# A change to a kernel

A Trainium2 kernel in Tile for eight cores. Each change is traced through the code before it is run; then its result is given, and at the end why.

## The inputs

From the reference program:

~~~python
D_MODEL = 1024
BATCH = 1
SEQ = 1024
DEPTH = 1
CHUNK = 64
D_MIX = D_MODEL
POOL_W = D_MIX // 2
POOL_WINDOWS = (2, 4, 8, 16)
N_POOL = len(POOL_WINDOWS)
POOL_GROUP = POOL_W // N_POOL
ATT_W = D_MIX - POOL_W
N_HEADS = 8
HEAD_DIM = ATT_W // N_HEADS
LEFT_CHUNKS = 8
BAND = (LEFT_CHUNKS + 1) * CHUNK
MAX_REL = 128
N_REL = 2 * MAX_REL + 1
D_FF = 2816
CONV_K = 3
PLE_DIM = 256
IN_COLS = POOL_W + 3 * ATT_W
EPS = 1e-6
kernel_name = "hybrid_pool_chunkattn_convffn_ple"
_drawn_inputs = setup_float32
def setup_float32(seed: int = 0) -> dict:
    key = jax.random.key(0)
    ks = jax.random.split(key, 20)
    f32 = jnp.float32
    nrm = lambda k, shape, s: (jax.random.normal(k, shape, f32) * s).astype(f32)
    return {
        "x": nrm(ks[0], (BATCH, SEQ, D_MODEL), 1.0),
        "p": nrm(ks[1], (DEPTH, BATCH, SEQ, PLE_DIM), 1.0),
        "norm_mix_g": 1.0 + nrm(ks[2], (DEPTH, D_MODEL), 0.02),
        "w_in": nrm(ks[3], (DEPTH, D_MODEL, IN_COLS), D_MODEL ** -0.5),
        "pool_w": nrm(ks[4], (DEPTH, N_POOL, POOL_GROUP, POOL_GROUP), POOL_GROUP ** -0.5),
        "pool_b": nrm(ks[5], (DEPTH, POOL_W), 0.01),
        "pool_scale": 1.0 + nrm(ks[6], (DEPTH, POOL_W), 0.1),
        "rel_bias": nrm(ks[7], (DEPTH, N_HEADS, N_REL), 0.5),
        "w_out": nrm(ks[8], (DEPTH, D_MIX, D_MODEL), 0.5 * D_MIX ** -0.5),
        "norm_ffn_g": 1.0 + nrm(ks[9], (DEPTH, D_MODEL), 0.02),
        "w_up": nrm(ks[10], (DEPTH, D_MODEL, 2 * D_FF), D_MODEL ** -0.5),
        "conv_w": nrm(ks[11], (DEPTH, CONV_K, D_FF), CONV_K ** -0.5),
        "conv_b": nrm(ks[12], (DEPTH, D_FF), 0.01),
        "w_down": nrm(ks[13], (DEPTH, D_FF, D_MODEL), 0.5 * D_FF ** -0.5),
        "norm_ple_g": 1.0 + nrm(ks[14], (DEPTH, D_MODEL), 0.02),
        "w_ple_gate": nrm(ks[15], (DEPTH, D_MODEL, D_MODEL), D_MODEL ** -0.5),
        "b_ple_gate": nrm(ks[16], (DEPTH, D_MODEL), 0.01),
        "w_ple": nrm(ks[17], (DEPTH, PLE_DIM, D_MODEL), 0.5 * PLE_DIM ** -0.5),
        "final_g": 1.0 + nrm(ks[18], (D_MODEL,), 0.02),
    }
def setup_float32(seed=0):
    import zlib
    import numpy as np
    out = dict(_drawn_inputs(seed))
    spreads = {}
    factors = {'norm_mix_g': 8.0,
     'pool_b': 42.288,
     'rel_bias': 3.711,
     'norm_ffn_g': 6.795,
     'conv_b': 39.396,
     'norm_ple_g': 64.0,
     'b_ple_gate': 64.0,
     'final_g': 8.423,
     'p': 2.801,
     'w_ple_gate': 4.211,
     'w_ple': 2.81}
    for name, (base, spread) in spreads.items():
        noise = np.random.default_rng([zlib.crc32(name.encode()), seed]).standard_normal(out[name].shape)
        drawn = base * np.exp(spread * noise) if base else spread * noise
        out[name] = __import__('jax').numpy.asarray(drawn.astype(out[name].dtype))
    for name, factor in factors.items():
        out[name] = (out[name] * factor).astype(out[name].dtype)
    return out
def setup_inputs():
    return {k: jnp.asarray(v).astype(jnp.bfloat16) for k, v in setup_float32(0).items()}
~~~

## The kernel

This version passes the check below.

~~~python
import numpy as np
import ml_dtypes
import concourse.bass as bass
import concourse.tile as tile
from concourse import mybir
BF = mybir.dt.bfloat16
FP = mybir.dt.float16
F32 = mybir.dt.float32
I32 = mybir.dt.int32
ACT = mybir.ActivationFunctionType
ALU = mybir.AluOpType
AX = mybir.AxisListType
EPS = 1e-6
SYNC = mybir.DependencyInfo(mybir.DependencyClass.Sync, mybir.DependencyReason.DATA)
NEG = -1e30
WINDOWS = (2, 4, 8, 16)
def input_shard_spec():
    c8 = ("core_a", "core_b", "hbm")
    return {
        "rel_bias": (None, c8, None),
        "conv_w": (None, None, c8),
        "conv_b": (None, c8),
    }
def _pool_tables():
    tab = np.zeros((8, 128, 3, 128), np.float32)
    tp = np.arange(128)[:, None]
    t = np.arange(128)[None, :]
    for r in range(8):
        win = WINDOWS[r // 2]
        inside = (tp <= t) & (tp > t - win)
        eye = (tp == t).astype(np.float32)
        tab[r, :, 0] = inside / win - eye
        tab[r, :, 1] = ((tp - 128) > t - win) / win
        tab[r, :, 2] = inside / np.minimum(t + 1, win) - eye
    return tab.reshape(8, 128, 384).astype(ml_dtypes.bfloat16)
def _consts():
    c = np.zeros((128, 3, 128), np.float32)
    c[:, 0] = np.eye(128)
    c[:, 1] = np.eye(128)[::-1]
    c[:, 2] = 1.0
    return c.reshape(128, 384).astype(ml_dtypes.bfloat16)
def _aug():
    a = np.zeros((4, 1024), np.float32)
    half = (np.arange(1024) % 128) >= 64
    a[0] = 1.0
    a[1] = np.where(half, -60000.0, 0.0)
    a[2] = 1.0
    a[3] = np.where(half, 0.0, 60000.0)
    return a.astype(np.float16)
def kernel(tc, ins, outs):
    nc = tc.nc
    out = outs[0]
    tab_d = nc.inline_tensor(_pool_tables(), name="pool_tab")
    const_d = nc.inline_tensor(_consts(), name="const_tab")
    aug_d = nc.inline_tensor(_aug(), name="aug_tab")
    ext_d = nc.dram_tensor("ext_bias", [1, 512], BF)
    pid = nc.sync.partition_id()
    me = bass.ds(pid, 1)
    pid2 = nc.scalar.partition_id()
    DMA = nc.sync.dma_start
    DMA2 = nc.scalar.dma_start
    DMA3 = nc.gpsimd.dma_start
    with (
        tc.sbuf_pool(name="sb", bufs=1) as sb,
        tc.sbuf_pool(name="w2", bufs=2) as w2,
        tc.psum_pool(name="pp", bufs=1) as pp,
    ):
        n_ps = [0]
        def ps(shape, dt=F32):
            n_ps[0] += 1
            return pp.tile(shape, dt, name=f"ps{n_ps[0]}", tag="ps", bufs=4)
        def psS(shape, dt=F32):
            n_ps[0] += 1
            return pp.tile(shape, dt, name=f"psS{n_ps[0]}", tag="S", bufs=2)
        big = sb.tile([128, 8192], BF, name="big")
        bigxv = big[:].bitcast(FP).rearrange("p (h k r i) -> p h k r i", h=2, r=8, k=8)
        bigv = big[:].rearrange("p (h k r i) -> p h k r i", h=2, r=8, k=8)
        xnTo = sb.tile([128, 2, 8, 64], FP, name="xnTo")
        msend = [sb.tile([128, 8, 64], BF, name=f"msend{h}") for h in range(2)]
        mrecv = [sb.tile([128, 8, 64], BF, name=f"mrecv{h}") for h in range(2)]
        hn = [sb.tile([128, 8, 64], BF, name=f"hn{h}") for h in range(2)]
        gsend = [[sb.tile([128, 8, 64], BF, name=f"gsend{h}{j}") for j in range(3)] for h in range(2)]
        grecv = [[sb.tile([128, 8, 64], BF, name=f"grecv{h}{j}") for j in range(3)] for h in range(2)]
        otok = sb.tile([128, 1024], BF, name="otok")
        FN = (128, 128, 96)
        shared = [big[:]] + [m[:] for m in mrecv] + [g[:] for hh in grecv for g in hh]
        with (
            tc.collective(replica_groups=[list(range(8))], shared_outs=shared, sems=20) as cc,
            tc.manual_schedule(),
        ):
            sems = list(cc.sems)
            si = 0
            def after(dma, ins):
                tc.add_manual_dep(dma.ins, ins.ins.name, SYNC, reason="load_order")
                return dma
            def send_all(dst, src, pat):
                nonlocal si
                n = cc.remote_dma_broadcast_einops(dst, src, remote_sem=sems[si], repeat=pat)
                cc.wait_inc(sems[si], n, acquire=[dst])
                si += 1
            def a2a(dst, src):
                nonlocal si
                n = cc.remote_dma_broadcast_einops(dst, src, remote_sem=sems[si], rearrange="R p S i -> S p R i")
                cc.wait_inc(sems[si], n, acquire=[dst])
                si += 1
            def rsqrt(dst, src, x, t):
                nc.vector.tensor_scalar(x, src, 1.0 / 1024, EPS, ALU.mult, ALU.add)
                nc.vector.tensor_scalar(dst.bitcast(I32), x.bitcast(I32), -0.5, float(0x5F3759DF), ALU.mult, ALU.add)
                for _ in range(2):
                    nc.vector.scalar_tensor_tensor(t, dst, -0.5, dst, ALU.mult, ALU.mult)
                    nc.vector.tensor_tensor(t, t, x, ALU.mult)
                    nc.vector.scalar_tensor_tensor(dst, t, 1.5, dst, ALU.add, ALU.mult)
            C3 = 0.375**0.5
            def rsqrt3(dst, src, x, t):
                nc.vector.tensor_scalar(x, src, 1.0 / 1024, EPS, ALU.mult, ALU.add)
                nc.vector.tensor_scalar(dst.bitcast(I32), x.bitcast(I32), -0.5, float(0x5F3759DF), ALU.mult, ALU.add)
                nc.vector.scalar_tensor_tensor(t, dst, C3, dst, ALU.mult, ALU.mult)
                nc.vector.tensor_tensor(t, t, x, ALU.mult)
                nc.vector.scalar_tensor_tensor(t, t, -10.0 / 3.0 * C3, t, ALU.add, ALU.mult)
                nc.vector.scalar_tensor_tensor(dst, t, 1.875, dst, ALU.add, ALU.mult)
            def bc(col, n=64):
                return col.unsqueeze(2).to_broadcast([128, col.shape[-1], n])
            warm = sb.tile([128, 2], F32, name="warm")
            nc.vector.memset(warm[:], 0.0)
            wz = w2.tile([128, 640], BF, name="wz", tag="PT")
            nc.vector.memset(wz[:], 0.0)
            nc.scalar.activation(warm[:, 0:1], warm[:, 1:2], ACT.Exp)
            def warm_pe(n):
                z = ps([128, 512])
                for _ in range(n):
                    nc.tensor.matmul(z[:], lhsT=wz[:, 0:128], rhs=wz[:, 0:512], start=True, stop=True)
            cst = sb.tile([128, 384], BF, name="cst")
            DMA2(cst[:], const_d[:])
            ident, anti, ones = cst[:, 0:128], cst[:, 128:256], cst[:, 256:384]
            x_own = sb.tile([128, 1024], BF, name="x_own")
            xv = ins["x"][0].rearrange("(h r t) d -> h r t d", h=2, r=8)
            DMA(x_own[0:64, :], xv[0, me].rearrange("o t d -> (o t) d"))
            DMA2(x_own[64:128, :], xv[1, bass.ds(pid2, 1)].rearrange("o t d -> (o t) d"))
            prm = sb.tile([8, 128], BF, name="prm")
            DMA2(prm[:], ins["norm_mix_g"].rearrange("o (k c) -> (o k) c", c=128))
            prmb = sb.tile([8, 128], BF, name="prmb")
            prmc = sb.tile([32, 128], BF, name="prmc")
            cvr = sb.tile([4, 352], BF, name="cvr")
            wqk = sb.tile([128, 8, 128], BF, name="wqk")
            wvu = sb.tile([128, 8, 128], BF, name="wvu")
            wi = ins["w_in"][0].rearrange("(k p) c -> p k c", p=128)
            def load_in(dst, base, eng=DMA, p=pid):
                return eng(dst, wi[:, :, bass.ds(p * 64 + base, 64)])
            load_in(wqk[:, :, 0:64], 512)
            pw = sb.tile([128, 4, 128], BF, name="pw")
            DMA(pw[:], ins["pool_w"][0].rearrange("g c d -> c g d"))
            woa = sb.tile([128, 4, 1024], BF, name="woa", tag="w8a")
            wov = ins["w_out"][0, 0:512].rearrange("(g p) d -> p g d", p=128)
            DMA(woa[:, 0:2], wov[:, 0:2])
            DMA(woa[:, 2:4], wov[:, 2:4])
            load_in(wqk[:, :, 64:128], 1024)
            ltab = sb.tile([128, 3, 128], BF, name="ltab")
            H = sb.tile([128, 2, 128], BF, name="H")
            hsrc = ext_d[0:1, 0:256]
            rsrc = ins["rel_bias"][0, :, 1:2]
            QT = sb.tile([128, 1024], FP, name="QT")
            KTn = sb.tile([128, 1024], FP, name="KTn")
            KTf = sb.tile([128, 1024], FP, name="KTf", tag="ktf")
            sc = sb.tile([128, 1], BF, name="sc")
            gts = sb.tile([128, 3, 1032], BF, name="gts")
            nc.gpsimd.memset(sc[:], 1.0)
            nc.gpsimd.memset(QT[64:128, :], 0.0)
            nc.gpsimd.memset(KTf[64:128, :], 0.0)
            DMA3(QT[64:66, :], aug_d[0:2, :])
            DMA3(KTf[64:66, :], aug_d[2:4, :])
            DMA3(sc[64:65, 0:1], ins["rel_bias"][0, :, 256:257])
            nc.gpsimd.memset(KTn[64:128, :], 0.0)
            nc.gpsimd.memset(gts[:, :, 0:8], 0.0)
            nc.gpsimd.tensor_scalar(QT[64:66, :], QT[64:66, :], sc[64:66, 0:1], None, ALU.mult)
            warm_pe(12)
            sqx = w2.tile([128, 1024], BF, name="sqx", tag="ct")
            ss = sb.tile([128, 2], F32, name="ss")
            nc.scalar.activation(sqx[:, 0:512], x_own[:, 0:512], ACT.Square, accum_out=ss[:, 0:1])
            nc.vector.scalar_tensor_tensor(sqx[:, 512:1024], x_own[:, 512:1024], 1.0, x_own[:, 512:1024], ALU.mult, ALU.mult, accum_out=ss[:, 1:2])
            DMA2(ext_d[0:1, 0:128], ins["rel_bias"][0, :, 129:257])
            rb = ins["rel_bias"][0, :, 256:257]
            DMA2(ext_d[0:1, 128:256].unsqueeze(2), bass.AP(tensor=rb.tensor, offset=rb.offset, ap=[[1, 1], [0, 128], [1, 1]]))
            DMA2(prmb[0:4, :], ins["pool_b"].rearrange("o (k c) -> (o k) c", c=128))
            DMA2(prmb[4:8, :], ins["pool_scale"].rearrange("o (k c) -> (o k) c", c=128))
            DMA(H[:, 0, :], bass.AP(tensor=hsrc.tensor, offset=0, ap=[[1, 128], [1, 128]]))
            DMA2(H[:, 1, :], bass.AP(tensor=rsrc.tensor, offset=rsrc.offset, ap=[[1, 128], [1, 128]]))
            rst1 = sb.tile([128, 1], F32, name="rst1")
            rsx1 = sb.tile([128, 1], F32, name="rsx1")
            rstd1 = sb.tile([128, 1], F32, name="rstd1")
            rstt1 = sb.tile([128, 1], F32, name="rstt1")
            nc.vector.tensor_tensor(rst1[:], ss[:, 0:1], ss[:, 1:2], ALU.add)
            identf = sb.tile([128, 128], FP, name="identf")
            nc.vector.tensor_copy(identf[:], ident)
            rsqrt(rstd1[:], rst1[:], rsx1[:], rstt1[:])
            xT = ps([128, 8, 128], BF)
            for k in range(8):
                nc.tensor.transpose(xT[:, k, :], x_own[:, 128 * k : 128 * k + 128], ident)
            prmT = sb.tile([128, 64], F32, name="prmT")
            tpg = ps([128, 64], BF)
            nc.tensor.transpose(tpg[:, 0:8], prm[:], ident[0:8, 0:8])
            nc.scalar.copy(prmT[:, 0:8], tpg[:, 0:8])
            gmix, pb, psc = prmT[:, 0:8], prmT[:, 8:12], prmT[:, 12:16]
            gffn, gple, gfin = prmT[:, 16:24], prmT[:, 24:32], prmT[:, 32:40]
            tpp = psS([128, 4, 128], BF)
            for g in range(4):
                nc.tensor.transpose(tpp[:, g, :], pw[:, g, :], ident)
            warm_pe(2)
            xn = sb.tile([128, 1024], FP, name="xn")
            tx = []
            for q in range(2):
                if q == 0:
                    nc.vector.tensor_scalar(xn[:, 0:512], x_own[:, 0:512], rstd1[:, 0:1], None, ALU.mult)
                else:
                    nc.scalar.activation(xn[:, 512:1024], x_own[:, 512:1024], ACT.Copy, scale=rstd1[:, 0:1])
                tp = ps([128, 4, 128], FP)
                tx.append(tp)
                for k in range(4):
                    nc.tensor.transpose(tp[:, k, :], xn[:, 128 * (4 * q + k) : 128 * (4 * q + k) + 128], identf[:])
            def gather_xn(h):
                ws = []
                for q in range(2):
                    ws += [0]
                    ws[q] = nc.vector.tensor_tensor(xnTo[:, h, 4 * q : 4 * q + 4, :], tx[q][:, :, 64 * h : 64 * h + 64], bc(gmix[:, 4 * q : 4 * q + 4]), ALU.mult)
                send_all(bigxv[:, h], xnTo[:, h], "R p k i -> S p k R i")
                return ws[h]
            tpq = psS([128, 64], BF)
            nc.tensor.transpose(tpq[:, 0:8], prmb[:], ident[0:8, 0:8])
            nc.scalar.copy(prmT[:, 8:16], tpq[:, 0:8])
            w = gather_xn(0)
            after(load_in(wvu[:, :, 0:64], 0), w)
            after(load_in(wvu[:, :, 64:128], 1536, DMA2, pid2), w)
            DMA(ltab[:].rearrange("p a b -> p (a b)"), tab_d[me].rearrange("o p f -> (o p) f"))
            bs = sb.tile([128, 4], BF, name="bs")
            nc.vector.tensor_tensor(bs[:], pb, psc, ALU.mult)
            pwT = sb.tile([128, 4, 128], BF, name="pwT")
            nc.vector.tensor_tensor(pwT[:], tpp[:], bc(psc, 128), ALU.mult)
            w = gather_xn(1)
            wtmp = sb.tile([128, 4, 1024], BF, name="wtmp", tag="w8b")
            Wc = sb.tile([128, 8, 1024], BF, name="Wc")
            after(DMA(Wc[64:128], ins["w_out"][0, 512:1024].rearrange("(r p) d -> p r d", p=64)), w)
            Wcv = Wc[:].rearrange("p (g s) d -> p g s d", s=2)
            for g in range(4):
                for e in range(2):
                    pm = ps([128, 512])
                    nc.tensor.matmul(pm[:], lhsT=pwT[:, g, :], rhs=woa[:, g, 512 * e : 512 * e + 512], start=True, stop=True)
                    if e == 0:
                        nc.scalar.copy(wtmp[:, g, 0:512], pm[:])
                    else:
                        nc.vector.tensor_copy(wtmp[:, g, 512:1024], pm[:])
            DMA(Wcv[0:64, :, 0, :], wtmp[0:64])
            DMA(Wcv[0:64, :, 1, :], wtmp[64:128])
            nc.gpsimd.memset(H[0:64, 1, 0:64], NEG)
            xTc = sb.tile([128, 2, 8, 64], F32, name="xTc")
            cbias = sb.tile([128, 8], F32, name="cbias")
            def bias_mm():
                pc = ps([128, 8])
                for o in range(8):
                    for g in range(4):
                        nc.tensor.matmul(pc[:, o : o + 1], lhsT=woa[:, g, 128 * o : 128 * o + 128], rhs=bs[:, g : g + 1], start=(g == 0), stop=(g == 3))
                nc.vector.tensor_copy(cbias[:], pc[:])
            def residual(h):
                nc.vector.tensor_tensor(xTc[:, h], xT[:, :, 64 * h : 64 * h + 64], bc(cbias[:]), ALU.add)
            vu = sb.tile([128, 8, 128], BF, name="vu")
            def qk_mm(h):
                pq = ps([128, 512])
                for k in range(8):
                    nc.tensor.matmul(pq[:], lhsT=wqk[:, k, :], rhs=bigxv[:, h, k], start=(k == 0), stop=(k == 7))
                return pq
            def qk_out(h, pq):
                cols = slice(512 * h, 512 * h + 512)
                nc.vector.tensor_scalar(QT[0:64, cols], pq[0:64, :], 0.125, None, ALU.mult)
                nc.scalar.copy(KTn[0:64, cols], pq[64:128, :])
                nc.gpsimd.tensor_copy(KTf[0:64, cols], KTn[0:64, cols])
            def vu_mm(h):
                pvu = ps([128, 4, 128])
                for t in range(4):
                    for k in range(8):
                        nc.tensor.matmul(pvu[:, t, :], lhsT=bigxv[:, h, k, 2 * t : 2 * t + 2, :].rearrange("p r i -> p (r i)"), rhs=wvu[:, k, :], start=(k == 0), stop=(k == 7))
                return pvu
            def vu_out(h, pvu):
                nc.vector.tensor_copy(vu[:, 4 * h : 4 * h + 4, :], pvu[:])
            st = [dict() for _ in range(8)]
            def scores(t):
                b0 = max(0, 4 - t)
                q = slice(128 * t, 128 * t + 128)
                S = psS([128, 1024])
                st[t].update(S=S, b0=b0, n=640 - 128 * b0)
                for b in range(b0, 5):
                    kb = t - 4 + b
                    ks = slice(128 * kb, 128 * kb + 128)
                    o = S[:, 128 * b : 128 * b + 128]
                    if b == 0:
                        nc.tensor.matmul(o, lhsT=QT[:, q], rhs=KTf[:, ks], start=True, stop=True)
                    elif b < 3:
                        nc.tensor.matmul(o, lhsT=QT[0:65, q], rhs=KTf[0:65, ks], start=True, stop=True)
                    else:
                        nc.tensor.matmul(o, lhsT=QT[:, q], rhs=KTn[:, ks], start=True, stop=False)
                        nc.tensor.matmul(o, lhsT=H[:, b - 3, :], rhs=anti, start=False, stop=True)
            def soft_exp(t):
                d = st[t]
                Sv = d["S"][:, 128 * d["b0"] : 640]
                nm = w2.tile([128, 1], F32, name="nm", tag="nm", bufs=3)
                nc.vector.tensor_reduce(nm[:], Sv, AX.X, ALU.max, negate=True)
                d["P"] = w2.tile([128, 640], BF, name="P", tag="P", bufs=3)
                d["sm"] = w2.tile([128, 1], F32, name="sm", tag="sm", bufs=3)
                nc.scalar.activation(d["P"][:, : d["n"]], Sv, ACT.Exp, bias=nm[:, 0:1], accum_out=d["sm"][:, 0:1])
            def soft_norm(t):
                d = st[t]
                rs = w2.tile([128, 1], F32, name="rs", tag="rs")
                nc.vector.reciprocal(rs[:], d["sm"][:])
                nc.vector.tensor_scalar(d["P"][:, : d["n"]], d["P"][:, : d["n"]], rs[:, 0:1], None, ALU.mult)
            def flip(t):
                d = st[t]
                n = d["n"]
                pt = ps([128, 640], BF)
                PT = w2.tile([128, 640], BF, name="PT", tag="PT")
                d["PT"] = PT
                for b in range(n // 128):
                    nc.tensor.transpose(pt[:, 128 * b : 128 * b + 128], d["P"][:, 128 * b : 128 * b + 128], ident)
                d["cp"] = (pt, PT, n)
            def flip_copy(t):
                pt, PT, n = st[t]["cp"]
                if t % 2 == 0 or t == 7:
                    nc.scalar.copy(PT[:, :n], pt[:, :n])
                else:
                    nc.vector.tensor_copy(PT[:, :n], pt[:, :n])
            def values(t):
                d = st[t]
                nb = d["n"] // 128
                po = ps([128, 128])
                d["po"] = po
                nc.tensor.matmul(po[0:64, :], lhsT=vu[:, t, 0:64], rhs=ltab[:, 2 if t == 0 else 0, :], start=True, stop=(t == 0))
                if t > 0:
                    nc.tensor.matmul(po[0:64, :], lhsT=vu[:, t - 1, 0:64], rhs=ltab[:, 1, :], start=False, stop=True)
                for b in range(nb):
                    nc.tensor.matmul(po[64:128, :], lhsT=vu[:, t - nb + 1 + b, 64:128], rhs=d["PT"][:, 128 * b : 128 * b + 128], start=(b == 0), stop=(b == nb - 1))
            def values_out(t):
                h, tt = divmod(t, 4)
                return nc.vector.tensor_copy(msend[h][:, 2 * tt : 2 * tt + 2, :].rearrange("p s i -> p (s i)"), st[t]["po"][:])
            mx = [dict(), dict()]
            def mix_mm(h, os):
                if "pm" not in mx[h]:
                    mx[h]["pm"] = ps([128, 8, 64])
                pm = mx[h]["pm"]
                for o in os:
                    for r in range(8):
                        nc.tensor.matmul(pm[:, o, :], lhsT=Wc[:, r, 128 * o : 128 * o + 128], rhs=mrecv[h][:, r, :], start=(r == 0), stop=(r == 7))
            def mix_res(h):
                hr = sb.tile([128, 8, 64], F32, name=f"hr{h}")
                mx[h]["hr"] = hr
                nc.vector.tensor_tensor(hr[:], mx[h]["pm"][:], xTc[:, h], ALU.add)
                sq = w2.tile([128, 8, 64], BF, name="sq", tag="sq")
                mx[h]["sq"] = sq
                nc.scalar.activation(sq[:], hr[:], ACT.Square)
                hg = w2.tile([128, 8, 64], F32, name="hg", tag="th", bufs=1)
                mx[h]["hg"] = hg
                nc.gpsimd.tensor_tensor(hg[:], hr[:], bc(gffn), ALU.mult)
            def mix_sum(h):
                pn = ps([128, 64])
                mx[h]["pn"] = pn
                for k in range(8):
                    nc.tensor.matmul(pn[:], lhsT=ones, rhs=mx[h]["sq"][:, k, :], start=(k == 0), stop=(k == 7))
            def mix_norm(h):
                x = w2.tile([128, 64], F32, name="rsx", tag="rsx")
                t = w2.tile([128, 64], F32, name="rst", tag="rst")
                rstd = w2.tile([128, 64], F32, name="rstd", tag="rstd")
                rsqrt3(rstd[:], mx[h]["pn"][:], x[:], t[:])
                nc.vector.tensor_tensor(hn[h][:], mx[h]["hg"][:], rstd[:].unsqueeze(1).to_broadcast([128, 8, 64]), ALU.mult)
                send_all(bigv[:, h], hn[h][:], "R p k i -> S p k R i")
            wple = sb.tile([128, 2, 1024], BF, name="wple")
            p_own = sb.tile([128, 256], BF, name="p_own")
            pT = sb.tile([128, 2, 128], BF, name="pT")
            pl = sb.tile([128, 2, 8, 64], F32, name="pl")
            def ple_t():
                tp = ps([128, 2, 128], BF)
                for k in range(2):
                    nc.tensor.transpose(tp[:, k, :], p_own[:, 128 * k : 128 * k + 128], ident)
                nc.vector.tensor_copy(pT[:], tp[:])
            def ple_mm(h):
                pm = ps([128, 8, 64])
                for o in range(8):
                    for k in range(2):
                        nc.tensor.matmul(pm[:, o, :], lhsT=wple[:, k, 128 * o : 128 * o + 128], rhs=pT[:, k, 64 * h : 64 * h + 64], start=(k == 0), stop=(k == 1))
                nc.scalar.mul(pl[:, h], pm[:], 0.5)
            wg = sb.tile([128, 8, 352], BF, name="wg")
            wv = sb.tile([128, 8, 352], BF, name="wv")
            wu = ins["w_up"][0].rearrange("(k p) f -> p k f", p=128)
            wd = sb.tile([128, 8, 3, 1024], BF, name="wd")
            wds = ins["w_down"][0].rearrange("(r f) d -> f r d", r=8)
            wpg = [None, None]
            pv = ins["p"][0, 0].rearrange("(h r t) d -> h r t d", h=2, r=8)
            def load_up():
                for h in range(2):
                    DMA(p_own[64 * h : 64 * h + 64, :], pv[h, me].rearrange("o t d -> (o t) d"))
                DMA(wple[:], ins["w_ple"][0].rearrange("(k p) d -> p k d", p=128))
                DMA(wg[:], wu[:, :, bass.ds(pid * 352, 352)])
                DMA(wv[:], wu[:, :, bass.ds(pid * 352 + 2816, 352)])
            def load_wd(i, ins_):
                j, rr = divmod(i, 2)
                after(DMA(wd[0 : FN[j], 4 * rr : 4 * rr + 4, j, :], wds[128 * j : 128 * j + FN[j], 4 * rr : 4 * rr + 4, :]), ins_)
            def load_gate(i, ins_):
                wpg[i] = sb.tile([128, 4, 1024], BF, name=f"wpg{i}", tag=("w8a", "w8b")[i])
                after(DMA(wpg[i][:], ins["w_ple_gate"][0, 512 * i : 512 * i + 512].rearrange("(k p) d -> p k d", p=128)), ins_)
            q0 = qk_mm(0)
            qk_out(0, q0)
            bias_mm()
            scores(0)
            scores(1)
            soft_exp(0)
            soft_exp(1)
            v0 = vu_mm(0)
            residual(0)
            soft_norm(0)
            vu_out(0, v0)
            soft_norm(1)
            scores(2)
            q1 = qk_mm(1)
            soft_exp(2)
            flip(0)
            qk_out(1, q1)
            flip_copy(0)
            scores(3)
            flip(1)
            flip_copy(1)
            soft_exp(3)
            soft_norm(2)
            v1 = vu_mm(1)
            values(0)
            vu_out(1, v1)
            values_out(0)
            residual(1)
            scores(4)
            load_up()
            for i, n in enumerate(["norm_ffn_g", "norm_ple_g"]):
                DMA2(prmc[8 * i : 8 * i + 8, :], ins[n].rearrange("o (k c) -> (o k) c", c=128))
            DMA2(prmc[16:24, :], ins["final_g"].rearrange("(k c) -> k c", c=128))
            DMA2(cvr[0:3, :], ins["conv_w"][0])
            DMA2(cvr[3:4, :], ins["conv_b"][:])
            tpr = ps([128, 64], BF)
            cvT = sb.tile([128, 3, 4], F32, name="cvT")
            tpc = ps([128, 3, 4], BF)
            dg = sb.tile([128, 8, 128], BF, name="dg")
            for i in range(2, 8):
                flip(i)
                if i + 2 < 8:
                    soft_exp(i + 2)
                if i + 1 < 8:
                    soft_norm(i + 1)
                if i + 3 < 8:
                    scores(i + 3)
                flip_copy(i)
                values(i - 1)
                if i == 6:
                    mix_res(0)
                if i == 7:
                    mix_sum(0)
                values_out(i - 1)
                if i == 4:
                    a2a(mrecv[0][:], msend[0][:])
                    ple_t()
                if i == 3:
                    nc.tensor.transpose(tpr[:, 0:24], prmc[0:24, :], ident[0:24, 0:24])
                    nc.vector.tensor_copy(prmT[:, 16:40], tpr[:, 0:24])
                    for j in range(3):
                        nc.tensor.transpose(tpc[0 : FN[j], j, :], cvr[0:4, 128 * j : 128 * j + FN[j]], ident[0:4, 0:4])
                    nc.vector.tensor_copy(cvT[:, 0:2], tpc[:, 0:2])
                    nc.vector.tensor_copy(cvT[0:96, 2], tpc[0:96, 2])
                if i == 5:
                    mix_mm(0, range(8))
            values(7)
            values_out(7)
            a2a(mrecv[1][:], msend[1][:])
            mix_norm(0)
            nc.scalar.activation(warm[:, 0:1], warm[:, 1:2], ACT.Gelu)
            ple_mm(0)
            ple_mm(1)
            mix_mm(1, range(8))
            mix_res(1)
            mix_sum(1)
            mix_norm(1)
            nc.gpsimd.tensor_tensor(dg[:], ident.unsqueeze(1).to_broadcast([128, 8, 128]), bc(gfin, 128), ALU.mult)
            def up(h, j):
                f = FN[j]
                pu = psS([128, 2, 512])
                for e, w in enumerate((wg, wv)):
                    for k in range(8):
                        nc.tensor.matmul(pu[0:f, e, :], lhsT=w[:, k, 128 * j : 128 * j + f], rhs=bigv[:, h, k], start=(k == 0), stop=(k == 7))
                o = 8 + 512 * h
                ev = nc.scalar.copy(gts[0:f, j, o : o + 512], pu[0:f, 0, :])
                ct = w2.tile([128, 512], F32, name="ct", tag="ct")
                nc.scalar.activation(ct[0:f], pu[0:f, 0, :], ACT.Identity, bias=cvT[0:f, j, 3:4], scale=cvT[0:f, j, 2:3])
                nc.vector.scalar_tensor_tensor(ct[0:f], gts[0:f, j, o - 1 : o + 511], cvT[0:f, j, 1:2], ct[0:f], ALU.mult, ALU.add)
                nc.vector.scalar_tensor_tensor(ct[0:f], gts[0:f, j, o - 2 : o + 510], cvT[0:f, j, 0:1], ct[0:f], ALU.mult, ALU.add)
                ge = w2.tile([128, 512], F32, name="ge", tag="ge")
                nc.scalar.activation(ge[0:f], ct[0:f], ACT.Gelu)
                nc.vector.tensor_tensor(gsend[h][j][0:f].rearrange("p s i -> p (s i)"), ge[0:f], pu[0:f, 1, :], ALU.mult)
                a2a(grecv[h][j][0:f], gsend[h][j][0:f])
                return ev
            bgz = None
            for h in range(2):
                for j in range(3):
                    ev = up(h, j)
                    i = 3 * h + j
                    if i == 0:
                        load_wd(0, ev)
                        load_wd(1, ev)
                        load_wd(2, ev)
                        bgz = sb.tile([128, 1024], BF, name="bgz", tag="ktf")
                        nc.gpsimd.memset(bgz[:], 0.0)
                    elif i < 4:
                        load_wd(i + 2, ev)
                        if i == 1:
                            DMA(bgz[0:1, :], ins["b_ple_gate"][:])
                    else:
                        load_gate(i - 4, ev)
            dn = [dict(), dict()]
            def down_mm(h, j, os):
                if "pd" not in dn[h]:
                    dn[h]["pd"] = ps([128, 8, 64])
                pd = dn[h]["pd"]
                f = FN[j]
                for o in os:
                    for r in range(8):
                        nc.tensor.matmul(
                            pd[:, o, :],
                            lhsT=wd[0:f, r, j, 128 * o : 128 * o + 128],
                            rhs=grecv[h][j][0:f, r, :],
                            start=(j == 0 and o == 0 and r == 0),
                            stop=(j == 2 and o == 7 and r == 7),
                            skip_group_check=True,
                        )
            HALF = (slice(0, 4), slice(4, 8))
            def down_out(h):
                h2 = sb.tile([128, 8, 64], F32, name=f"h2{h}")
                sq = w2.tile([128, 8, 64], BF, name="sq", tag="sq")
                hp = w2.tile([128, 8, 64], BF, name="hp", tag="hp")
                dn[h].update(h2=h2, sq=sq, hp=hp)
                for c in HALF:
                    nc.vector.tensor_tensor(h2[:, c], dn[h]["pd"][:, c], mx[h]["hr"][:, c], ALU.add)
                    nc.scalar.activation(sq[:, c], h2[:, c], ACT.Square)
                for c in HALF:
                    nc.vector.tensor_tensor(hp[:, c], h2[:, c], bc(gple[:, c]), ALU.mult)
            def down_norm(h):
                pn = ps([128, 64])
                for k in range(8):
                    nc.tensor.matmul(pn[:], lhsT=ones, rhs=dn[h]["sq"][:, k, :], start=(k == 0), stop=(k == 7))
                x = w2.tile([128, 64], F32, name="rsx", tag="rsx")
                t = w2.tile([128, 64], F32, name="rst", tag="rst")
                rstd = w2.tile([128, 64], F32, name="rstd", tag="rstd")
                rsqrt3(rstd[:], pn[:], x[:], t[:])
                sd = w2.tile([128, 64], BF, name="sd", tag="sd")
                nc.vector.tensor_tensor(sd[:], x[:], rstd[:], ALU.mult)
                dn[h].update(rstd=rstd, sd=sd)
            def gate_mm(h, kh, oh):
                if "pg" not in dn[h]:
                    dn[h]["pg"] = [ps([128, 4, 64]) for _ in range(2)]
                pg = dn[h]["pg"][oh]
                for o in range(4):
                    for k in range(4):
                        oc = 128 * (4 * oh + o)
                        nc.tensor.matmul(pg[:, o, :], lhsT=wpg[kh][:, k, oc : oc + 128], rhs=dn[h]["hp"][:, 4 * kh + k, :], start=(kh == 0 and o == 0 and k == 0), stop=False, skip_group_check=True)
            def gate_bias(h, oh):
                for o in range(4):
                    oc = 128 * (4 * oh + o)
                    nc.tensor.matmul(dn[h]["pg"][oh][:, o, :], lhsT=bgz[:, oc : oc + 128], rhs=dn[h]["sd"][:], start=False, stop=(o == 3), skip_group_check=True)
            def gate_elem(h):
                d = dn[h]
                z = w2.tile([128, 8, 64], F32, name="th", tag="th", bufs=1)
                hb = w2.tile([128, 8, 64], BF, name="hb", tag="hb")
                sq = w2.tile([128, 8, 64], BF, name="sq", tag="sq")
                d.update(hb=hb, sqf=sq)
                for oh, c in enumerate(HALF):
                    nc.vector.tensor_tensor(z[:, c], d["pg"][oh][:], d["rstd"][:].unsqueeze(1).to_broadcast([128, 4, 64]), ALU.mult)
                    nc.scalar.activation(z[:, c], z[:, c], ACT.Tanh, scale=0.5)
                for oh, c in enumerate(HALF):
                    nc.vector.scalar_tensor_tensor(z[:, c], z[:, c], 1.0, pl[:, h, c], ALU.add, ALU.mult)
                    nc.vector.tensor_tensor(hb[:, c], d["h2"][:, c], z[:, c], ALU.add)
                    nc.scalar.activation(sq[:, c], hb[:, c], ACT.Square)
            def gate_fin(h, pieces):
                d = dn[h]
                sl = slice(64 * h, 64 * h + 64)
                pn = ps([128, 1])
                po = [ps([128, 512]) for _ in range(2)]
                for k in range(8):
                    nc.tensor.matmul(po[k // 4][sl, 128 * (k % 4) : 128 * (k % 4) + 128], lhsT=d["hb"][:, k, :], rhs=dg[:, k, :], start=True, stop=True)
                for k in range(8):
                    nc.tensor.matmul(pn[sl, :], lhsT=d["sqf"][:, k, :], rhs=ones[:, 0:1], start=(k == 0), stop=(k == 7))
                rf = sb.tile([128, 1], F32, name=f"rf{h}")
                xs = sb.tile([128, 1], F32, name=f"xs{h}")
                ts_ = sb.tile([128, 1], F32, name=f"ts{h}")
                rsqrt3(rf[sl], pn[sl, :], xs[sl], ts_[sl])
                nc.scalar.activation(otok[sl, 0:512], po[0][sl, :], ACT.Copy, scale=rf[sl, 0:1])
                if h == 0:
                    nc.scalar.activation(otok[sl, 512:1024], po[1][sl, :], ACT.Copy, scale=rf[sl, 0:1])
                else:
                    nc.vector.tensor_scalar(otok[sl, 512:1024], po[1][sl, :], rf[sl, 0:1], None, ALU.mult)
                fin = big[:].rearrange("p (r d) -> p r d", r=8)
                ov = out[0].rearrange("(h r t) d -> h t r d", h=2, r=8)
                w = 1024 // pieces
                for c in range(pieces):
                    cs = slice(w * c, w * c + w)
                    send_all(fin[sl, :, cs], otok[sl, cs], "R p d -> S p R d")
                for c in range(pieces):
                    cs = slice(w * c, w * c + w)
                    DMA(ov[h][:, :, cs], fin[sl, :, cs])
            O8 = range(8)
            for j in range(3):
                down_mm(0, j, O8)
            down_out(0)
            down_mm(1, 0, O8)
            down_norm(0)
            for kh in range(2):
                for oh in range(2):
                    gate_mm(0, kh, oh)
            gate_bias(0, 0)
            gate_bias(0, 1)
            gate_elem(0)
            down_mm(1, 1, O8)
            down_mm(1, 2, range(3))
            gate_fin(0, 1)
            down_mm(1, 2, range(3, 8))
            down_out(1)
            gate_mm(1, 0, 0)
            down_norm(1)
            gate_mm(1, 0, 1)
            gate_mm(1, 1, 0)
            gate_bias(1, 0)
            gate_mm(1, 1, 1)
            gate_bias(1, 1)
            gate_elem(1)
            gate_fin(1, 4)
~~~

## The check

Each version is built for the chip and then run in the instruction-level simulator with its race detector on. The run must end, and the outputs must be finite and agree with the reference within bounds. A version can fail by a data race, a semaphore race, a deadlock, NaN or inf, wrong values, a read of memory that it has not written, or a refusal by the build. The simulator fills memory that was never written with NaN and refuses most reads of bytes that still belong to an earlier tile. Tile gives a tile its slot at its first write; tiles of one tag take their slots in the order in which the code first writes them, while other ready work may be reordered; a deadlock over slots is found when the kernel is built.

## Change 1, to the kernel above

~~~diff
--- before.py
+++ after.py
@@ -111,11 +111,13 @@
                     nc.vector.tensor_tensor(t, t, x, ALU.mult)
                     nc.vector.scalar_tensor_tensor(dst, t, 1.5, dst, ALU.add, ALU.mult)
             C3 = 0.375**0.5
-            def rsqrt3(dst, src, x, t):
+            def rsqrt3(dst, src, x, t, between=None):
                 nc.vector.tensor_scalar(x, src, 1.0 / 1024, EPS, ALU.mult, ALU.add)
                 nc.vector.tensor_scalar(dst.bitcast(I32), x.bitcast(I32), -0.5, float(0x5F3759DF), ALU.mult, ALU.add)
                 nc.vector.scalar_tensor_tensor(t, dst, C3, dst, ALU.mult, ALU.mult)
                 nc.vector.tensor_tensor(t, t, x, ALU.mult)
+                if between is not None:
+                    between()
                 nc.vector.scalar_tensor_tensor(t, t, -10.0 / 3.0 * C3, t, ALU.add, ALU.mult)
                 nc.vector.scalar_tensor_tensor(dst, t, 1.875, dst, ALU.add, ALU.mult)
             def bc(col, n=64):
@@ -171,7 +173,6 @@
             DMA3(sc[64:65, 0:1], ins["rel_bias"][0, :, 256:257])
             nc.gpsimd.memset(KTn[64:128, :], 0.0)
             nc.gpsimd.memset(gts[:, :, 0:8], 0.0)
-            nc.gpsimd.tensor_scalar(QT[64:66, :], QT[64:66, :], sc[64:66, 0:1], None, ALU.mult)
             warm_pe(12)
             sqx = w2.tile([128, 1024], BF, name="sqx", tag="ct")
             ss = sb.tile([128, 2], F32, name="ss")
@@ -191,14 +192,14 @@
             nc.vector.tensor_tensor(rst1[:], ss[:, 0:1], ss[:, 1:2], ALU.add)
             identf = sb.tile([128, 128], FP, name="identf")
             nc.vector.tensor_copy(identf[:], ident)
+            prmT = sb.tile([128, 64], F32, name="prmT")
+            tpg = ps([128, 64], BF)
+            nc.tensor.transpose(tpg[:, 0:8], prm[:], ident[0:8, 0:8])
+            nc.vector.tensor_copy(prmT[:, 0:8], tpg[:, 0:8])
             rsqrt(rstd1[:], rst1[:], rsx1[:], rstt1[:])
             xT = ps([128, 8, 128], BF)
             for k in range(8):
                 nc.tensor.transpose(xT[:, k, :], x_own[:, 128 * k : 128 * k + 128], ident)
-            prmT = sb.tile([128, 64], F32, name="prmT")
-            tpg = ps([128, 64], BF)
-            nc.tensor.transpose(tpg[:, 0:8], prm[:], ident[0:8, 0:8])
-            nc.scalar.copy(prmT[:, 0:8], tpg[:, 0:8])
             gmix, pb, psc = prmT[:, 0:8], prmT[:, 8:12], prmT[:, 12:16]
             gffn, gple, gfin = prmT[:, 16:24], prmT[:, 24:32], prmT[:, 32:40]
             tpp = psS([128, 4, 128], BF)
@@ -225,8 +226,8 @@
                 return ws[h]
             tpq = psS([128, 64], BF)
             nc.tensor.transpose(tpq[:, 0:8], prmb[:], ident[0:8, 0:8])
+            w = gather_xn(0)
             nc.scalar.copy(prmT[:, 8:16], tpq[:, 0:8])
-            w = gather_xn(0)
             after(load_in(wvu[:, :, 0:64], 0), w)
             after(load_in(wvu[:, :, 64:128], 1536, DMA2, pid2), w)
             DMA(ltab[:].rearrange("p a b -> p (a b)"), tab_d[me].rearrange("o p f -> (o p) f"))
@@ -235,21 +236,23 @@
             pwT = sb.tile([128, 4, 128], BF, name="pwT")
             nc.vector.tensor_tensor(pwT[:], tpp[:], bc(psc, 128), ALU.mult)
             w = gather_xn(1)
+            nc.vector.tensor_scalar(QT[64:66, :], QT[64:66, :], sc[64:66, 0:1], None, ALU.mult)
+            nc.gpsimd.memset(H[0:64, 1, 0:64], NEG)
             wtmp = sb.tile([128, 4, 1024], BF, name="wtmp", tag="w8b")
             Wc = sb.tile([128, 8, 1024], BF, name="Wc")
             after(DMA(Wc[64:128], ins["w_out"][0, 512:1024].rearrange("(r p) d -> p r d", p=64)), w)
             Wcv = Wc[:].rearrange("p (g s) d -> p g s d", s=2)
-            for g in range(4):
+            def fold(g, eng):
                 for e in range(2):
                     pm = ps([128, 512])
                     nc.tensor.matmul(pm[:], lhsT=pwT[:, g, :], rhs=woa[:, g, 512 * e : 512 * e + 512], start=True, stop=True)
-                    if e == 0:
-                        nc.scalar.copy(wtmp[:, g, 0:512], pm[:])
+                    if eng[e] == "a":
+                        nc.scalar.copy(wtmp[:, g, 512 * e : 512 * e + 512], pm[:])
                     else:
-                        nc.vector.tensor_copy(wtmp[:, g, 512:1024], pm[:])
-            DMA(Wcv[0:64, :, 0, :], wtmp[0:64])
-            DMA(Wcv[0:64, :, 1, :], wtmp[64:128])
-            nc.gpsimd.memset(H[0:64, 1, 0:64], NEG)
+                        nc.vector.tensor_copy(wtmp[:, g, 512 * e : 512 * e + 512], pm[:])
+            def fold_move():
+                DMA(Wcv[0:64, :, 0, :], wtmp[0:64])
+                DMA(Wcv[0:64, :, 1, :], wtmp[64:128])
             xTc = sb.tile([128, 2, 8, 64], F32, name="xTc")
             cbias = sb.tile([128, 8], F32, name="cbias")
             def bias_mm():
@@ -261,9 +264,10 @@
             def residual(h):
                 nc.vector.tensor_tensor(xTc[:, h], xT[:, :, 64 * h : 64 * h + 64], bc(cbias[:]), ALU.add)
             vu = sb.tile([128, 8, 128], BF, name="vu")
-            def qk_mm(h):
-                pq = ps([128, 512])
-                for k in range(8):
+            def qk_mm(h, ks=range(8), pq=None):
+                if pq is None:
+                    pq = ps([128, 512])
+                for k in ks:
                     nc.tensor.matmul(pq[:], lhsT=wqk[:, k, :], rhs=bigxv[:, h, k], start=(k == 0), stop=(k == 7))
                 return pq
             def qk_out(h, pq):
@@ -271,9 +275,10 @@
                 nc.vector.tensor_scalar(QT[0:64, cols], pq[0:64, :], 0.125, None, ALU.mult)
                 nc.scalar.copy(KTn[0:64, cols], pq[64:128, :])
                 nc.gpsimd.tensor_copy(KTf[0:64, cols], KTn[0:64, cols])
-            def vu_mm(h):
-                pvu = ps([128, 4, 128])
-                for t in range(4):
+            def vu_mm(h, ts=range(4), pvu=None):
+                if pvu is None:
+                    pvu = ps([128, 4, 128])
+                for t in ts:
                     for k in range(8):
                         nc.tensor.matmul(pvu[:, t, :], lhsT=bigxv[:, h, k, 2 * t : 2 * t + 2, :].rearrange("p r i -> p (r i)"), rhs=wvu[:, k, :], start=(k == 0), stop=(k == 7))
                 return pvu
@@ -360,11 +365,11 @@
                 mx[h]["pn"] = pn
                 for k in range(8):
                     nc.tensor.matmul(pn[:], lhsT=ones, rhs=mx[h]["sq"][:, k, :], start=(k == 0), stop=(k == 7))
-            def mix_norm(h):
+            def mix_norm(h, between=None):
                 x = w2.tile([128, 64], F32, name="rsx", tag="rsx")
                 t = w2.tile([128, 64], F32, name="rst", tag="rst")
                 rstd = w2.tile([128, 64], F32, name="rstd", tag="rstd")
-                rsqrt3(rstd[:], mx[h]["pn"][:], x[:], t[:])
+                rsqrt3(rstd[:], mx[h]["pn"][:], x[:], t[:], between)
                 nc.vector.tensor_tensor(hn[h][:], mx[h]["hg"][:], rstd[:].unsqueeze(1).to_broadcast([128, 8, 64]), ALU.mult)
                 send_all(bigv[:, h], hn[h][:], "R p k i -> S p k R i")
             wple = sb.tile([128, 2, 1024], BF, name="wple")
@@ -404,33 +409,19 @@
             q0 = qk_mm(0)
             qk_out(0, q0)
             bias_mm()
+            fold(0, "ad")
+            residual(0)
             scores(0)
             scores(1)
             soft_exp(0)
             soft_exp(1)
+            fold(1, "ad")
             v0 = vu_mm(0)
-            residual(0)
+            residual(1)
             soft_norm(0)
+            fold(2, "aa")
             vu_out(0, v0)
-            soft_norm(1)
             scores(2)
-            q1 = qk_mm(1)
-            soft_exp(2)
-            flip(0)
-            qk_out(1, q1)
-            flip_copy(0)
-            scores(3)
-            flip(1)
-            flip_copy(1)
-            soft_exp(3)
-            soft_norm(2)
-            v1 = vu_mm(1)
-            values(0)
-            vu_out(1, v1)
-            values_out(0)
-            residual(1)
-            scores(4)
-            load_up()
             for i, n in enumerate(["norm_ffn_g", "norm_ple_g"]):
                 DMA2(prmc[8 * i : 8 * i + 8, :], ins[n].rearrange("o (k c) -> (o k) c", c=128))
             DMA2(prmc[16:24, :], ins["final_g"].rearrange("(k c) -> k c", c=128))
@@ -440,45 +431,62 @@
             cvT = sb.tile([128, 3, 4], F32, name="cvT")
             tpc = ps([128, 3, 4], BF)
             dg = sb.tile([128, 8, 128], BF, name="dg")
-            for i in range(2, 8):
+            for i in range(8):
                 flip(i)
+                if i == 2:
+                    scores(4)
                 if i + 2 < 8:
                     soft_exp(i + 2)
                 if i + 1 < 8:
                     soft_norm(i + 1)
-                if i + 3 < 8:
+                if i + 3 < 8 and i != 1:
                     scores(i + 3)
                 flip_copy(i)
-                values(i - 1)
+                if i == 0:
+                    q1 = qk_mm(1, range(4))
+                    fold(3, "aa")
+                    fold_move()
+                    load_up()
+                if 0 < i < 7 and i != 4:
+                    values(i - 1)
                 if i == 6:
                     mix_res(0)
-                if i == 7:
-                    mix_sum(0)
-                values_out(i - 1)
+                if 0 < i < 7 and i != 4:
+                    values_out(i - 1)
+                if i == 1:
+                    qk_mm(1, range(4, 8), q1)
+                    qk_out(1, q1)
+                if i == 2:
+                    v1 = vu_mm(1, (0,))
+                if i == 3:
+                    vu_mm(1, (1, 2), v1)
+                    values(3)
+                    values_out(3)
+                    a2a(mrecv[0][:], msend[0][:])
                 if i == 4:
-                    a2a(mrecv[0][:], msend[0][:])
-                    ple_t()
-                if i == 3:
+                    vu_mm(1, (3,), v1)
+                    vu_out(1, v1)
                     nc.tensor.transpose(tpr[:, 0:24], prmc[0:24, :], ident[0:24, 0:24])
                     nc.vector.tensor_copy(prmT[:, 16:40], tpr[:, 0:24])
                     for j in range(3):
                         nc.tensor.transpose(tpc[0 : FN[j], j, :], cvr[0:4, 128 * j : 128 * j + FN[j]], ident[0:4, 0:4])
                     nc.vector.tensor_copy(cvT[:, 0:2], tpc[:, 0:2])
                     nc.vector.tensor_copy(cvT[0:96, 2], tpc[0:96, 2])
+                    mix_mm(0, range(0, 4))
                 if i == 5:
-                    mix_mm(0, range(8))
+                    ple_t()
+                    mix_mm(0, range(4, 8))
+            mix_sum(0)
+            values(6)
+            values_out(6)
             values(7)
-            values_out(7)
+            mix_norm(0, lambda: values_out(7))
             a2a(mrecv[1][:], msend[1][:])
-            mix_norm(0)
             nc.scalar.activation(warm[:, 0:1], warm[:, 1:2], ACT.Gelu)
             ple_mm(0)
             ple_mm(1)
             mix_mm(1, range(8))
             mix_res(1)
-            mix_sum(1)
-            mix_norm(1)
-            nc.gpsimd.tensor_tensor(dg[:], ident.unsqueeze(1).to_broadcast([128, 8, 128]), bc(gfin, 128), ALU.mult)
             def up(h, j):
                 f = FN[j]
                 pu = psS([128, 2, 512])
@@ -500,6 +508,10 @@
             for h in range(2):
                 for j in range(3):
                     ev = up(h, j)
+                    if h == 0 and j == 0:
+                        mix_sum(1)
+                        mix_norm(1)
+                        nc.gpsimd.tensor_tensor(dg[:], ident.unsqueeze(1).to_broadcast([128, 8, 128]), bc(gfin, 128), ALU.mult)
                     i = 3 * h + j
                     if i == 0:
                         load_wd(0, ev)
@@ -516,17 +528,17 @@
             dn = [dict(), dict()]
             def down_mm(h, j, os):
                 if "pd" not in dn[h]:
-                    dn[h]["pd"] = ps([128, 8, 64])
+                    dn[h]["pd"] = psS([128, 2, 512])
                 pd = dn[h]["pd"]
                 f = FN[j]
                 for o in os:
                     for r in range(8):
                         nc.tensor.matmul(
-                            pd[:, o, :],
+                            pd[:, o // 4, 64 * (o % 4) : 64 * (o % 4) + 64],
                             lhsT=wd[0:f, r, j, 128 * o : 128 * o + 128],
                             rhs=grecv[h][j][0:f, r, :],
-                            start=(j == 0 and o == 0 and r == 0),
-                            stop=(j == 2 and o == 7 and r == 7),
+                            start=(j == 0 and o % 4 == 0 and r == 0),
+                            stop=(j == 2 and o % 4 == 3 and r == 7),
                             skip_group_check=True,
                         )
             HALF = (slice(0, 4), slice(4, 8))
@@ -535,11 +547,12 @@
                 sq = w2.tile([128, 8, 64], BF, name="sq", tag="sq")
                 hp = w2.tile([128, 8, 64], BF, name="hp", tag="hp")
                 dn[h].update(h2=h2, sq=sq, hp=hp)
-                for c in HALF:
-                    nc.vector.tensor_tensor(h2[:, c], dn[h]["pd"][:, c], mx[h]["hr"][:, c], ALU.add)
+                for i, c in enumerate(HALF):
+                    nc.vector.tensor_tensor(h2[:, c], dn[h]["pd"][:, i, 0:256].rearrange("p (o i) -> p o i", o=4), mx[h]["hr"][:, c], ALU.add)
                     nc.scalar.activation(sq[:, c], h2[:, c], ACT.Square)
-                for c in HALF:
-                    nc.vector.tensor_tensor(hp[:, c], h2[:, c], bc(gple[:, c]), ALU.mult)
+                    if i == 0:
+                        nc.vector.tensor_tensor(hp[:, c], h2[:, c], bc(gple[:, c]), ALU.mult)
+                nc.vector.tensor_tensor(hp[:, c], h2[:, c], bc(gple[:, c]), ALU.mult)
             def down_norm(h):
                 pn = ps([128, 64])
                 for k in range(8):
@@ -607,7 +620,7 @@
             for j in range(3):
                 down_mm(0, j, O8)
             down_out(0)
-            down_mm(1, 0, O8)
+            down_mm(1, 0, range(4))
             down_norm(0)
             for kh in range(2):
                 for oh in range(2):
@@ -615,17 +628,17 @@
             gate_bias(0, 0)
             gate_bias(0, 1)
             gate_elem(0)
+            down_mm(1, 0, range(4, 8))
             down_mm(1, 1, O8)
-            down_mm(1, 2, range(3))
             gate_fin(0, 1)
-            down_mm(1, 2, range(3, 8))
+            down_mm(1, 2, O8)
             down_out(1)
             gate_mm(1, 0, 0)
+            gate_mm(1, 0, 1)
             down_norm(1)
-            gate_mm(1, 0, 1)
             gate_mm(1, 1, 0)
+            gate_mm(1, 1, 1)
             gate_bias(1, 0)
-            gate_mm(1, 1, 1)
             gate_bias(1, 1)
             gate_elem(1)
             gate_fin(1, 4)
~~~

### Trace

1. Hunks in order.
 - `rsqrt3` gets `between`, a callback in the middle of its vector chain.
 - The `QT[64:66]` scaling goes from gpsimd to vector, after `gather_xn(1)`. The `H` memset moves up.
 - `tpg` (tag "ps") is written before `xT`, and its copy moves to vector. The copy of `prmT[:, 8:16]` moves behind `gather_xn(0)`.
 - The fold into `wtmp` becomes `fold(g, eng)` and `fold_move()`, called later.
 - `qk_mm` and `vu_mm` can be split. The attention loop runs i=0..7 with new places for `q1`, `v1`, `values`, `mix_mm` and `a2a`.
 - `mix_norm(0)` takes `values_out(7)` as `between`, and its send now precedes the `mrecv[1]` exchange. `mix_sum(1)`/`mix_norm(1)` move behind `up(0, 0)`.
 - `pd` goes from "ps" (one bank) to "S" (two banks), with new starts and stops. `down_out` is reordered.
 - In the tail, `down_mm(1, 2, ...)` moves wholly behind `gate_fin(0, 1)`.

2. QT on vector: `tensor_scalar(QT[64:66, :], QT[64:66, :], sc[64:66, 0:1], ...)`. Both operands start at partition 64. The bf16 `[P, 1]` scalar is legal on VectorE by the Trainium skill's VectorE page. `sc` rows come from the memset to 1.0 and the DMA into row 64. Row 65 keeps -60000, inside fp16. `scores(0)` comes later. Closed.

3. `prmT`: the vector copy fills columns 0:8 before `gather_xn(0)` reads `gmix`. Columns 8:16 are filled by scalar before `bs` reads `pb, psc`. Columns 16:40 are filled at i=4, before `mix_res(0)` at i=6 reads `gffn`. Closed.

4. Early "ps" slots (four). z takes s0, tpg s1, xT s2, the second z s3, tx0 and tx1 s0 and s1, q0 s3. `pc` needs tx0, freed by `gather_xn(1)` on vector. fold(0) needs tx1 and then q0, freed by `qk_out`. fold(1) and v0 follow while xT still lives; `residual(1)` frees xT before fold(2). Every release sits earlier on vector or scalar than anything that needs the later PE write. The copies of fold(2) are on scalar behind exp 0 and 1, whose scores are already issued. No cycle.

5. The loop.
 - i=0: pt0, q1 (k 0..3), two fold(3) tiles; pt0 is freed by `flip_copy(0)`.
 - i=1: pt1, po0, q1 ends after k 4..7 and `qk_out(1)`.
 - i=2: pt2, `scores(4)`, po1, v1 begins with t=0. `scores(4)` needs columns 512 up of QT and KT, written by `qk_out(1)` at i=1.
 - i=3: pt3, po2, v1, po3: exactly four, each with its own reader.
 - i=4: pt4, v1 ends at `vu_out(1, v1)`, then tpr, tpc and the mix tile.
 - i=5: pt5, po4, the `ple_t` tile and the mix tile: four.
 - i=7 and after: pt7, then pn, po6, po7.

 No PE write waits on a later PE instruction.

6. Could `values` read unwritten `vu`? `values(3)` at i=3 uses vu 0..3, from `vu_out(0)`. `values(4)` at i=5 uses vu 4, written at i=4. PT has two slots: `flip_copy(4)` needs `values(2)` (i=3), and `flip_copy(7)` needs `values(5)` (i=6). P and sm have three slots; P3 at i=1 needs flip(0). S4 needs `soft_exp(2)`, S5 needs `soft_exp(3)`, both earlier. Closed.

7. Split groups: q1 has its own bank, so the `start` of other tiles cannot clear its bits. In v1 each t finishes its eight k before the next start in that bank. Closed.

8. Folding: `fold_move` after fold(3) reads all of `wtmp`; `mix_mm(0, range(0, 4))` at i=4 follows. `wpg` takes the slots of `woa` and `wtmp` only later. Closed.

9. `pd` in "S": o=0 starts bank 0 and o=4 starts bank 1, each at j=0, r=0. The PSUM page says `first_mm` clears the bank's bits, so o=1..3 overwrite first and add afterwards. Only `range(4)` of h=1 runs first, which leaves bank 1 for `range(4, 8)` with its own start at o=4. `down_out` reads `pd[:, i, 0:256]`, 4×64 columns. pd0 waits for `up(1, 1)` and pd1 for `up(1, 2)`, both released by vector. The last `c` after the loop is `HALF[1]`, so both halves of `hp` are written. Closed.

10. h=1 gate: pgA, pgB, then pn; the three tiles of `gate_fin(0)` are freed by vector and scalar. Closed.

11. Cross-core reuse of `big`, first half. `mix_norm(0)` writes every peer's `bigv[:, 0]`. The sender holds `mrecv[0]` from every peer, and a peer sends that after `values(3)`, which needs its `q0` and `v0`. Its reads of `bigxv[:, 0]` are over. For h=1, `mrecv[1]` follows `values(7)`, hence v1 and q1. Ordered.

12. Cross-core reuse, second time. `fin = big[:].rearrange("p (r d) -> p r d", r=8)`, and `send_all(fin[sl, :, cs], otok[sl, cs], ...)` for h=0 writes partitions 0..63 over all 8192 columns on every core. That covers `bigv[:, 1]` (columns 4096..8191), read by `up(1, 0)`, `up(1, 1)` and `up(1, 2)` through `rhs=bigv[:, h, k]`. What shows core A that core B has finished `up(1, 2)`?

13. Before the change, `down_mm(1, 2, range(3))` stood on PE ahead of `gate_fin(0, 1)`. It reads `grecv[1][2]`, filled by every peer only after that peer's `up(1, 2)`. The TensorE page says MATMULs start and complete in program order, so the `po` matmuls, `otok` and the send came after every peer's last read.

14. After the change the PE order is `down_mm(1, 1, O8)`, `gate_fin(0, 1)`, `down_mm(1, 2, O8)`. The send of A now rests on `grecv[0][0..2]`, `grecv[1][0]` and `grecv[1][1]`. B sends `gsend[1][1]` when its vector multiply for `up(1, 1)` ends. B's `up(1, 2)` matmuls stand behind `up(1, 1)` on PE, and nothing in that send waits for them; their S slot waits only on `up(1, 0)`.

15. Other paths? The inputs of `gate_elem(0)`, `hb`, `sqf` and `rf` come from h=0 data. `load_gate(1, ev)` waits on A's own `up(1, 2)` only, as would any local tracking of `big`. The body of `cc.wait_inc` is left out. If it blocked the sending queue on `grecv[1][2]`, or if the sends waited for a ready signal from peers, order would return; no printed line shows either. The engines page says only semaphores order engines, so none orders B's matmul read against A's remote write.

16. In time the overlap is unlikely, since A still runs the h=0 gate and 64 matmuls of `down_mm(1, 1)`. So values probably stay right, but a detector of unordered accesses needs no overlap.

17. Weighing: slots, banks, values and initial writes all close. The one open place is the remote write into `fin[0:64]` against a peer's read of `bigv[:, 1]` in `up(1, 2)`, whose ordering wait moved behind the send. The forecast is a data race, with doubt left by the unseen collective helper.

Verdict before the run: it fails with a data race (chance of passing: 40 in 100).

### Result

The version failed with a data race.

~~~text
concourse.bass_interp.WorkerRaceCondition: Worker process crashed during simulation: 1 (exit code 1), 2 (exit code 1), 3 (exit code 1), 4 (exit code 1), 5 (exit code 1), 6 (exit code 1), 7 (exit code 1), 8 (exit code 1)
Worker 1 raised bass_rust.RaceCondition: Multi-core race on big_107: prior op issued by core 0, current op issued by core 4 (detected on core 0)
WRITE(big_107) without proper synchronization with prior op READ(big_107) which is core 0 PE instruction #1094, but this WRITE is only synchronized with core 0 PE instructions through #1076.
Prior Instruction I-1069 :  PE Matmult out=[dt.float32@psS60_1060_set+512:[[1024, 96], [1, 512]]] in=[dt.bfloat16@big_107_set+4096:[[8192, 128], [1, 512]], dt.bfloat16@wv_275_set+256:[[2816, 128], [1, 96]]] start_tensor_calc=True stop_tensor_calc=False tile_size=(128, 128) tile_position=(0, 0) ldweights=False  layer=timed_kernel
Current Instruction I-1557 :  PL RemoteDMABroadcastHostgenTriggerAnt wait:S[Activation_88]>=56 out=[dt.bfloat16@big_107_set:[[8192, 64], [1, 8192]]] in=[dt.bfloat16@otok_127_set:[[1024, 64], [1, 1024]]] contiguous_bytes=2048 remote_sem=113 remote_sem_name=collective_12_88 local_sem_update=SyncUpdate(sync_type='semaphore', id=142, ant_name='DMAHOSTGEN1_88', update_mode='sem-add-imm', update_value=16, update_reg=None) src_stride_d=0 src_stride_i=262144 src_stride_j=0 dst_stride_s=2048 dst_stride_i=262144 dst_stride_j=0 dim_i=64 dim_j=1 dst_shared=False cce=0 cce_dtype=0 replica_group_size=8 port [cut]
Prior Instruction Traceback:
File "kernel.py", line 510, in kernel
ev = up(h, j)
File "kernel.py", line 495, in up
nc.tensor.matmul(pu[0:f, e, :], lhsT=w[:, k, 128 * j : 128 * j + f], rhs=bigv[:, h, k], start=(k == 0), stop=(k == 7))
~~~

## Trying a fix

Step 14 found it: core 4's `send_all` from `otok` writes `big` partitions 0..63 on core 0, unordered with core 0's PE read #1094 in `up(1, 2)` and ordered only through #1076. `gate_fin(0, 1)` needs a read of `grecv[1][2]` ahead of it on PE.

~~~diff
--- before.py
+++ after.py
@@ -631,6 +631,7 @@
             down_mm(1, 0, range(4, 8))
             down_mm(1, 1, O8)
+            down_mm(1, 2, range(3))
             gate_fin(0, 1)
-            down_mm(1, 2, O8)
+            down_mm(1, 2, range(3, 8))
             down_out(1)
             gate_mm(1, 0, 0)
~~~

`down_mm(1, 2, range(3))` waits for all peers' `gsend[1][2]`, each sent after that peer's last `up(1, 2)` matmul. The `po` matmuls, `otok` and the send follow on this chain. No tile is added, and `pd` keeps its two bank starts at j=0. Peers reach `up(1, 2)` before this wait, so no cycle forms. The earlier reuse of `big` rests on `mrecv`; a race hidden elsewhere is the remaining risk. Chance of passing: 90 in 100.

The patched version passed the check.

The pass confirms that a read of `grecv[1][2]` ahead of the h=0 send orders it behind every peer's `up(1, 2)`; the patched version was not run on a chip. The patch cures the fault. It gives up that part of the change which let `gate_fin(0, 1)` run before the `grecv[1][2]` exchange arrives. The whole `down_mm(1, 2, O8)` ahead of `gate_fin(0, 1)` would give the same order.

## Why change 1 failed

The deciding rule is the message's: a remote write must be synchronized with every prior read of the bytes, on whichever core the read runs. `cc.wait_inc` executes nothing by default, and users of the acquired buffer wait. So the proof that peers had finished was the read of `grecv[1][2]` by `down_mm(1, 2, range(3))`, ahead of the send's `po` matmuls on PE.

On a chip, only the checker objects as far as the print shows: core 0's `up(1, 2)` is queued directly behind `up(1, 1)`, while core 4 must still receive that exchange, run 64 matmuls and `gate_fin`; not run.

The trace in hindsight. Steps 12 to 14 decided it, and they hold: the moved `down_mm(1, 2, ...)` had carried the proof that peers had finished `up(1, 2)`. Putting three of its output blocks back ahead of `gate_fin(0, 1)` was enough for the patched version to pass. Step 15 left a doubt over the body of `cc.wait_inc`. That doubt is settled: by default it holds no engine, so it did not hold this send, and the message shows that nothing else ordered the pair. Step 16's likely timing was a guess that no run tests.

To carry over. When a PE block that reads a received buffer moves behind a remote send, check whether its wait was the only evidence that every peer had finished reading the shared memory which that send overwrites.
